# A change to a kernel

A Trainium2 kernel in raw Bass. Each change is traced through the code before it is run; then its result is given, and at the end why.

## The inputs

From the reference program:

~~~python
D_MODEL = 1024
BATCH = 1
SEQ = 512
DEPTH = 1
N_GROUPS = 4
GROUP_WIDTH = D_MODEL // N_GROUPS
HEAD_DIM = 64
GROUP_HEADS = GROUP_WIDTH // HEAD_DIM
CONV_CH = GROUP_WIDTH
CONV_WIDTH = 3
NSA_HEADS = GROUP_HEADS
CMP_LEN = 32
CMP_STRIDE = 16
SLC_LEN = 64
N_SLC = 16
WINDOW = 512
CMP_HIDDEN = GROUP_WIDTH
MLA_HEADS = GROUP_HEADS
Q_LORA = 3 * GROUP_WIDTH // 4
KV_LORA = GROUP_WIDTH // 2
NOPE_DIM = HEAD_DIM
ROPE_DIM = HEAD_DIM // 2
V_DIM = HEAD_DIM
ROPE_THETA = 10000.0
SB_HEADS = GROUP_HEADS
N_BUCKETS = 32
MAX_DISTANCE = 128
D_FF = 4 * D_MODEL
Q_BLOCK = 128
EPS = 1e-6
A_SIZES = [CONV_CH] * 3
NSA_SIZES = [NSA_HEADS * HEAD_DIM] + [HEAD_DIM] * 6 + [3 * NSA_HEADS]
MLA_SIZES = [Q_LORA, KV_LORA, ROPE_DIM]
SB_SIZES = [SB_HEADS * HEAD_DIM] * 3
IN_SIZES = A_SIZES + NSA_SIZES + MLA_SIZES + SB_SIZES
IN_COLS = sum(IN_SIZES)
f32 = jnp.float32
DEPTH_2 = 2
N_MIXERS = 2
CONV_WIDTH_2 = 31
HGRN_HEADS = 8
HGRN_DK = D_MODEL // HGRN_HEADS
CHUNK = 64
def setup_inputs(seed=0):
    out = dict(first_inputs(seed))
    for name, value in second_inputs(seed + 1).items():
        if name != "x":
            out[name + "_2"] = value
    return out
def setup_inputs(seed=0):
    import zlib
    import numpy as np
    out = dict(_drawn_inputs(seed))
    spreads = {}
    factors = {'conv_b': 6.911,
     'nsa_q_norm': 8.0,
     'nsa_k_norm': 8.0,
     'mla_q_a_norm': 7.399,
     'mla_kv_norm': 5.377,
     'mla_q_norm': 8.0,
     'mla_k_norm': 7.435,
     'out_norm_w': 3.776,
     'norm2_w': 3.689,
     'norm1_g_2': 6.578,
     'norm2_g_2': 9.257,
     'ada_b_2': 4.506,
     'conv_dw_b_2': 64.0,
     'conv_ln_g_2': 64.0,
     'conv_ln_b_2': 200.0,
     'hgrn_lb_logits_2': 8.0,
     'hgrn_gn_g_2': 26.929}
    for name, (base, spread) in spreads.items():
        noise = np.random.default_rng([zlib.crc32(name.encode()), seed]).standard_normal(out[name].shape)
        drawn = base * np.exp(spread * noise) if base else spread * noise
        out[name] = __import__('jax').numpy.asarray(drawn.astype(out[name].dtype))
    for name, factor in factors.items():
        out[name] = (out[name] * factor).astype(out[name].dtype)
    return out
~~~

## The kernel

This version passes the check below. Parts that the changes do not touch are left out, as marked.

~~~python
import math
from contextlib import ExitStack
import numpy as np
import concourse.bass as bass
from concourse import mybir
F32 = mybir.dt.float32
F32R = mybir.dt.float32r
I32 = mybir.dt.int32
BF16 = mybir.dt.bfloat16
ALU = mybir.AluOpType
ACT = mybir.ActivationFunctionType
AXX = mybir.AxisListType.X
S = 512
D = 1024
KC = 8
# ... lines 16 to 21 left out
NSPLIT = 2
# ... lines 23 to 34 left out
COFF = {}
# ... lines 36 to 39 left out
NCON = _o
# ... lines 41 to 69 left out
def interleave(*tasks):
    live = [[list(steps), n, 0] for steps, n in tasks]
    out = []
    while live:
        x = min(live, key=lambda v: (v[2] + 1) / v[1])
        x[2] += 1
        if x[0]:
            out += x[0].pop(0)
        else:
            live.remove(x)
    return out
def wide(v, *dims):
    return bass.AP(v.tensor, v.offset, [list(v.ap[0])] + [list(d) for d in dims])
class Engine:
# ... lines 84 to 86 left out
    def wait_ge(self, sem, value):
        if value > self.met.get(id(sem), 0):
            self.e.wait_ge(sem, value)
            self.met[id(sem)] = value
# ... lines 91 to 96 left out
    def load_table(self, func):
        want = TABLES.get(func)
        if want and self.table != want:
            self.table = want
            self.e.preload_act_table_set(want)
    def act(self, out, in_, func, **kw):
        self.load_table(func)
        return self.e.activation(out, in_, func, **kw)
class Names:
    pass
class Banks:
# ... lines 108 to 112 left out
        self.mm = 0
    def claim(self, key, b, readers=1, told=True):
        assert key not in self.of
        before = self.emptied[b]
        self.used[b] += told
        self.emptied[b] += readers
        self.of[key] = (b, self.used[b], self.emptied[b])
        return b, before
# ... lines 121 to 125 left out
    def full(self, key):
        b, n, _ = self.of[key]
        return self.full_[b], n
    def evac(self, key):
        b, _, n = self.of[key]
        return self.evac_[b], n
# ... lines 132 to 137 left out
def chunk(c, parts=4):
    return [[("w", c, q, parts)] for q in range(parts)]
def jobs(lo, hi):
    out = []
    for k in range(lo, hi + 3):
        turn = []
# ... lines 144 to 159 left out
    for at, step in more:
        turns[at].append(step)
    return turns
def mix_steps():
# ... lines 164 to 171 left out
    two = chunk(6) + chunk(7) + chunk(8) + chunk(9)
    two = behind(two, *((h + 2, ("rev", h)) for h in range(4)), *((h + 3, ("reve", h)) for h in range(4)), (8, ("t8add",)))
# ... lines 174 to 191 left out
    early, late = four + passes[:-9], passes[-9:]
# ... lines 193 to 196 left out
class Job:
    def __init__(self, k):
        self.k = k
        self.s, self.p, self.u = k % 2, k % 3, k % 4
        self.kind = "mla" if k < 16 else "sb" if k < 32 else "nsa"
# ... lines 202 to 204 left out
        self.h = r % 4
        self.n = 128 * (self.i + 1)
# ... lines 207 to 241 stand in the diff
NU = {"mix": 0, "ffn": 1, "conv": 2, "m0": 3, "hgrn": 4, "m1": 5, "final": 6}
HH = {n: 8 * i for i, n in enumerate(("mix", "wout", "ffn", "conv", "cout", "m0", "hgrn", "hout", "m1"))}
HL = {"mix": 0, "wout": 8, "ffn": 10, "conv": 18, "cout": 26, "m0": 34, "hgrn": 42, "hout": 50, "m1": 58}
HH_OUT = {c: n for n, c in enumerate(OUT_ORDER)}
FIRST = {"ffn": ("ffn1", 0), "conv": ("cin", 0), "m0": ("m01", 0), "hgrn": ("hin", 0), "m1": ("m11", 0)}
# ... lines 247 to 250 left out
def allocate(nc, ctx, a):
    P = Program()
    P.nc, P.a = nc, a
    def sb(name, shape, dt=F32, where=ctx):
        return where.enter_context(nc.sbuf_tensor(name, shape, dt))
    def sem(name):
        return ctx.enter_context(nc.semaphore(name))
    P.PS = [ctx.enter_context(nc.psum_tensor(f"ps{i}", [128, 512], F32)) for i in range(8)]
    P.own = {n: sem("own_" + n) for n in ("pe", "act", "dve", "sp")}
    Z = P.Z = Names()
    Z.full, Z.evac = [sem(f"full{b}") for b in range(8)], [sem(f"evac{b}") for b in range(8)]
    P.banks = Banks(Z.full, Z.evac)
    Z.x, Z.con, Z.mla, Z.ns, Z.oh, Z.sc, Z.sc2, Z.mask = (sem(n) for n in (
        "x_in", "con_in", "mla_in", "ns_in", "oh_in", "scr_out", "scr_in", "mask_in"))
    Z.cond_in = [sem(f"cond_in{i}") for i in range(2)]
    Z.ring = [sem(f"ring{i}") for i in range(NRAW)]
    Z.out = sem("stored")
    Z.whi, Z.wlo, Z.ada, Z.mod, Z.cw1, Z.cond = (sem(n) for n in (
        "w_hi", "w_lo", "ada_col", "mod", "cw1_used", "cond"))
    Z.sq, Z.acc, Z.rs, Z.xn, Z.hh, Z.hl = (sem(n) for n in ("sq", "acc", "rs", "xn", "hh", "hl"))
    Z.sqr, Z.fh, Z.fl = (sem(n) for n in ("hid", "hid_hi", "hid_lo"))
    (Z.kr, Z.sqm, Z.bsum, Z.inv, Z.lat, Z.rot, Z.qr, Z.rq, Z.sb, Z.kk, Z.t8, Z.zeros, Z.bl, Z.pa, Z.pd, Z.lg, Z.hs,
     Z.kc, Z.cl, Z.ce, Z.cp, Z.yasq, Z.yan, Z.gr, Z.yn, Z.gate) = (sem("m_" + n) for n in (
        "kr", "sqm", "bsum", "inv", "lat", "rot", "qr", "rq", "sb", "kk", "t8", "zeros", "bl", "pa", "pd", "lg", "hs",
        "kc", "cl", "ce", "cp", "yasq", "yan", "gr", "yn", "gate"))
# ... lines 276 to 283 stand in the diff
    P.hl = sb("hl", [128, KC, S], F32R)
    P.raw = [sb(f"raw{i}", [128, KC, QC]) for i in range(NRAW)]
    P.WH = [sb(f"wh{i}", [128, KC, QC], F32R) for i in range(NSPLIT)]
    P.WL = [sb(f"wl{i}", [128, KC, QC], F32R) for i in range(NSPLIT)]
    P.vec = sb("vec", [128, NVEC])
    P.con = sb("con", [128, 384])
    P.epst = sb("epst", [128, 1])
    P.mod = sb("mod", [128, 96])
    P.ag = sb("ag", [128, 32])
    P.R = sb("R", [128, S])
    P.ident, P.ones, P.bd = P.con[:, 0:128], P.con[:, 128:256], P.con[:, 256:384]
    P.sq = [sb(f"nrm_sq{i}", [128, S]) for i in range(2)]
    P.acc = sb("nrm_acc", [128, S])
    M = P.M = Names()
    with ExitStack() as ph:
        M.y = sb("my", [128, 4, 768], where=ph)
        M.vtok = sb("mvt", [128, 4, 384], where=ph)
        M.vml = sb("mvm", [128, 4, 256], where=ph)
        M.L = [sb(f"mL{i}", [128, S], where=ph) for i in range(2)]
        M.P = [sb(f"mP{i}", [128, S], where=ph) for i in range(2)] + [P.acc]
        M.PT = [sb(f"mPT{i}", [128, S], where=ph) for i in range(2)]
        M.st1 = sb("mst", [128, 16], where=ph)
        M.tA, M.tB = P.sq
        M.sqT = [sb(f"msq{i}", [128, S], where=ph) for i in range(2)]
        M.skT = [sb(f"msk{i}", [128, S], where=ph) for i in range(2)]
        M.T8 = sb("mT8", [128, 4, S], where=ph)
        M.qn = [sb(f"mqn{i}", [128, S], where=ph) for i in range(2)]
        M.ks = sb("mks", [128, S], where=ph)
        M.kw = sb("mkw", [128, S], where=ph)
        M.kc2 = [sb(f"mkc{i}", [128, S], where=ph) for i in range(2)]
        M.G = sb("mG", [128, 4, 12], where=ph)
        M.rel = sb("mrel", [32, 4], where=ph)
        M.cw2 = sb("mcw2", [128, 2, 2, 64], where=ph)
        M.vcz = sb("mvcz", [128, 4, 64], where=ph)
        M.hd = sb("mhd", [128, 2, 2, 32], where=ph)
        M.kcT = sb("mkcT", [128, 32], where=ph)
        M.sc = sb("msc", [128, 4, 16], where=ph)
        M.ms = sb("mms", [128, 128], where=ph)
        M.mc = sb("mmc", [128, S], where=ph)
        M.qh = sb("mqh", [128, 4, S], where=ph)
        M.kh = sb("mkh", [128, 4, S], where=ph)
        M.rq = sb("mrq", [128, 2, 16], where=ph)
        M.g96 = sb("mg96", [128, 1], where=ph)
        X = P.xT
        M.cs = X[:, 0:2, :].rearrange("p a b -> p (a b)")
        M.cos, M.sin = M.cs[:, 0:S], M.cs[:, S:2 * S]
        M.wq = X[:, 2:4, :]
        M.wkv = X[:, 4, :]
        M.cq = [X[:, 5, :], X[:, 6, :]]
        M.kv = X[:, 7, :]
        Xf = X[:, 0:3, :].rearrange("p a b -> p (a b)")
        M.C = [Xf[:, 0:S + 1], Xf[:, S + 1:2 * S + 2]]
        M.SQ = [M.tA, M.P[0], M.P[1], M.L[1]]
        M.kraw = M.L[0]
        M.rot = M.PT
        M.stage = M.sqT[0]
        M.junk = M.tB[:, 0:256]
        M.yf = M.y[:, :, :].rearrange("p a b -> p (a b)")
        M.oh = [M.yf[0:32, 512:1024], M.yf[0:32, 1536:1664]]
        M.rev = M.yf[:, 2304:2432]
        M.t8 = M.T8[0:4, 0:2, :].rearrange("p a b -> p (a b)")
        qf = M.qh[:, :, :].rearrange("p a b -> p (a b)")
        kf = M.kh[:, :, :].rearrange("p a b -> p (a b)")
        M.bl = [qf[:, 496 * x:496 * x + 496].rearrange("p (a b) -> p a b", a=16) for x in range(2)]
        M.PcT = qf[:, 992:1504]
        M.Lc, M.Ok, M.Pc = (kf[:, 512 * x:512 * x + 512].rearrange("p (a b) -> p a b", a=16) for x in range(3))
        M.hid = kf[0:31, 512:768]
        M.va, M.vb = kf[:, 1536:2048], qf[:, 1504:2018]
        M.ya = M.kc2
    P.scr = nc.dram_tensor("scr", [4, 640], F32).ap()
    P.F = {}
# ... lines 355 to 375 left out
    H = P.H = Names()
    with ExitStack() as ph:
        H.y = sb("hy", [128, 8, S], where=ph)
        H.msk = sb("hmsk", [128, 7, 128], I32, ph)
        H.W = [sb(f"hW{i}", [128, 4, S], where=ph) for i in range(2)]
        H.WB = sb("hWB", [128, 2, S], where=ph)
# ... lines 382 to 391 stand in the diff
        H.omlb = sb("homlb", [128, 8], where=ph)
    P.slabs = slab_list()
    P.index = {s: n for n, s in enumerate(P.slabs)}
    P.split_order = [n for n, s in enumerate(P.slabs) if s[0] in SPLIT_KINDS]
    P.split_pos = {n: p for p, n in enumerate(P.split_order)}
    P.spent = {}
    P.early = {name: P.split_pos[P.index[slab]] + 1 for name, slab in FIRST.items()}
    P.cw1_spent = {}
    return P
def V(P, name, i=0, n=1, p=128):
# ... lines 402 to 409 left out
def pieces(P, p, part=None):
# ... lines 411 to 414 left out
def diag(x):
# ... lines 416 to 432 left out
def pe_project(pe, P, key, slab, m, need, xh=None, xl=None, M=128, order=range(KC), bank=None, parts=1):
    Z, PS = P.Z, P.PS
    p = P.split_pos[P.index[slab]]
    xh = xh or (lambda k: P.hh[:, k, :])
    xl = xl or (lambda k: P.hl[:, k, :])
    b, before = P.banks.claim_mm(key) if bank is None else P.banks.claim(key, bank)
    wh, wl = P.WH[p % NSPLIT], P.WL[p % NSPLIT]
    c = slice(128 * m, 128 * m + M)
    out = PS[b][0:M, :]
    pe.wait_ge(Z.evac[b], before)
    pe.wait_ge(Z.wlo, p + 1)
    n = len(order)
    for i, k in enumerate(order):
        for w in need(k):
            pe.wait_ge(*w)
        pe.e.matmul(out, wh[:, k, c], xh(k), start=i == 0, stop=False)
        pe.e.matmul(out, wh[:, k, c], xl(k), start=False, stop=False)
        t = pe.e.matmul(out, wl[:, k, c], xh(k), start=False, stop=i == n - 1)
        if i == n - 1:
            t.then_inc(Z.full[b], 1)
            P.spent[p] = P.banks.full(key)
        elif (i + 1) % (n // parts) == 0:
            yield
    yield
def pe_whole(*args, **kw):
    for _ in pe_project(*args, **kw):
        pass
def pe_pair(a, b):
    for _ in zip(a, b):
        pass
def pe_row_sum(pe, P, name):
    Z, n = P.Z, NU[name] + 1
    b, before = P.banks.claim_mm(("row", name))
# ... lines 466 to 470 left out
    if name in FIRST:
        b, before = P.banks.claim(("idle", name), 7, readers=0, told=False)
        pe.wait_ge(Z.evac[b], before)
        for _ in range(6):
            pe.e.matmul(P.PS[b][:, 0:384], P.ones, P.con[:, :], start=True, stop=True)
def normed(P, name):
    return lambda k: [(P.Z.hl, HL[name] + k + 1)]
def pe_out(pe, P, name, need, begun=()):
# ... lines 479 to 487 left out
    Z, F, f = P.Z, P.F[name], 32 * ("ffn", "m0", "m1").index(name)
# ... lines 489 to 498 left out
def pe_mix(pe, P):
    Z, M, PS, banks = P.Z, P.M, P.PS, P.banks
    mm, tr = pe.e.matmul, pe.e.transpose
    ident, ones = P.ident, P.ones
    live = {}
    def take(key, b, readers=1, told=True):
        _, before = banks.claim(key, b, readers=readers, told=told)
        pe.wait_ge(Z.evac[b], before)
        return PS[b], b
    def take_mm(key):
        b, before = banks.claim_mm(key)
# ... lines 510 to 514 left out
    for step in MIX_STEPS:
        kind = step[0]
        if kind == "w":
            c, q, parts = step[1:]
# ... lines 519 to 522 left out
        elif kind == "lsum":
            o, _ = take("cq", 6, told=False)
# ... lines 525 to 528 left out
            o, _ = take("kv", 7, told=False)
# ... lines 530 to 552 left out
        elif kind == "nsum":
            u = "n" + str(step[1])
            o, _ = take(u, 5 + step[1], told=False)
            x = squares(u)
            mm(o[:, :], P.bd, x[:, :], start=True, stop=True).then_inc(Z.bsum, 1)
        elif kind == "ksum":
            u = "k" + str(step[1])
            o, _ = take(u, 2 + step[1], told=False)
# ... lines 561 to 571 left out
        elif kind == "tok":
# ... lines 573 to 575 left out
            pe.wait_ge(*banks.evac(("w", c)))
            for j in range(4):
                t = tr(o[:, j * p:(j + 1) * p], src[0:p, j * 128:(j + 1) * 128], ident[0:p, 0:p])
            t.then_inc(Z.full[b], 1)
        elif kind == "bias":
            pe.wait_ge(Z.ns, 48)
            pe.wait_ge(Z.oh, 48)
            for x, n in enumerate((512, 128)):
                o, b = take(("bias", x), 2 + x)
                mm(o[0:4, 0:n], M.rel[:, :], M.oh[x], start=True, stop=True).then_inc(Z.full[b], 1)
        elif kind == "rev":
            o, b = take(step, 7)
            pe.wait_ge(Z.sc2, 16)
            mm(o[:, :], M.rev, M.T8[:, step[1], :], start=True, stop=True).then_inc(Z.full[b], 1)
# ... lines 590 to 613 left out
        elif kind == "av":
            J = JOBS[step[1]]
            o, _ = take(step, 6)
# ... lines 617 to 646 left out
        elif kind == "cmpt":
            x = step[1]
            o, _ = take(step, 7)
# ... lines 650 to 665 left out
        elif kind == "kcs":
            o, _ = take("kcsum", 7, told=False)
# ... lines 668 to 724 left out
def pe_conv(pe, P):
    Z, C, PS, banks = P.Z, P.C, P.PS, P.banks
    mm = pe.e.matmul
# ... lines 728 to 731 left out
    for j in range(KC):
# ... lines 733 to 735 left out
        b, before = banks.claim(("tap", j), 4 + i)
# ... lines 737 to 744 left out
    _, before = banks.claim("mean", 2)
    pe.wait_ge(Z.evac[2], before)
# ... lines 747 to 749 left out
    mm(PS[2][:, :], P.ones, C.y[:, 7, :], start=False, stop=True).then_inc(Z.full[2], 1)
    _, before = banks.claim("var", 3, told=False)
    pe.wait_ge(Z.evac[3], before)
    for j in range(KC):
        pe.wait_ge(Z.var_sq, j + 1)
        mm(PS[3][:, :], P.ones, C.sg[j % 2][:, :], start=j == 0, stop=j == 7).then_inc(Z.var, 1)
# ... lines 756 to 762 stand in the diff
        nonlocal lvl
        lvl += 1
        return 2 + (lvl - 1) % 2
    for step in HGRN_STEPS:
# ... lines 767 to 783 stand in the diff
            pe.wait_ge(Z.evac[b], before)
            pe.wait_ge(Z.ds, h + 1)
            for j in range(4):
                s = slice(j * 128, (j + 1) * 128)
                t = mm(PS[b][:, s], H.kk[:, s], H.qs[h % 2][:, s], start=True, stop=True)
            t.then_inc(Z.full[b], 1)
        elif kind == "lv":
            h, l = step[1:]
            w = level_arrays(H, h, l)
            b, before = banks.claim(step, level_bank())
            pe.wait_ge(Z.evac[b], before)
# ... lines 795 to 801 left out
        elif kind == "x128":
            h, w = step[1], level_arrays(H, step[1], 7)
            b, before = banks.claim(step, level_bank())
# ... lines 805 to 810 left out
        elif kind == "x256":
            h, w = step[1], level_arrays(H, step[1], 8)
            for d in range(2):
                b, before = banks.claim(("x256", h, d), 6 - d)
                q0 = 256 * (1 - d)
                pe.wait_ge(Z.evac[b], before)
                pe.wait_ge(Z.up, 8 * h + 8)
                pe.wait_ge(Z.sw, 8 * h + 8)
                for x in range(2):
                    j = 2 * d + x
                    t = mm(PS[b][:, x * 256:(x + 1) * 256], w[:, K1, j * 128:(j + 1) * 128], w[:, Q1, q0:q0 + 256],
                           start=True, stop=True)
                t.then_inc(Z.full[b], 1)
        elif kind == "pv":
            h = step[1]
            _, before = banks.claim(step, 5)
            pe.wait_ge(Z.evac[5], before)
# ... lines 828 to 842 stand in the diff
                _, before = banks.claim(("ns", h // 4), 7, told=False)
                pe.wait_ge(Z.evac[7], before)
            pe.wait_ge(Z.os, h + 1)
            mm(PS[7][32 * g:32 * g + 32, :], P.ones[:, 0:32], H.tmp[:, :], start=True, stop=True).then_inc(Z.ns, 1)
        elif kind == "sc":
            h, g = step[1], step[1] % 4
            _, before = banks.claim(step, 6)
            pe.wait_ge(Z.evac[6], before)
# ... lines 851 to 853 left out
        elif kind == "hout":
            begun = [pe_project(pe, P, ("hout", c), ("hout", c // 2), c % 2, normed(P, "hout"), parts=8, bank=b)
# ... lines 856 to 875 left out
def act_split(act, P, p, part=None):
    if p >= len(P.split_order):
        return
    Z, n = P.Z, P.split_order[p]
# ... lines 880 to 884 left out
def act_slab(act, P, slab, part=None):
    p = P.split_pos[P.index[slab]] + 1
    if p not in P.early.values():
        act_split(act, P, p, part)
def act_copy(act, P, key, dst, part=slice(0, 128), cols=slice(0, 512)):
# ... lines 890 to 892 left out
def act_rsqrt(act, P, b, p, n, cols=slice(0, 512)):
# ... lines 894 to 898 left out
    Z, n = P.Z, NU[name]
# ... lines 900 to 914 left out
def act_rsqrt_of(act, P, key, p, n, cols=slice(0, 512)):
    P.ln_evac = P.banks.evac(key)[1]
    act_rsqrt(act, P, P.banks.bank(key), p, n, cols)
def act_norm(act, P, name, shift=None):
    Z = P.Z
# ... lines 920 to 937 left out
    Z, F, f = P.Z, P.F[name], 32 * ("ffn", "m0", "m1").index(name)
# ... lines 939 to 967 left out
        act.did(act.act(o, o, ACT.Ln, scale=1.0 / n, bias=P.epst[0:p, :]))
# ... lines 969 to 972 left out
def act_mix(act, P):
    Z, M, PS, banks = P.Z, P.M, P.PS, P.banks
# ... lines 975 to 980 left out
    for step in MIX_STEPS:
        kind = step[0]
        if kind == "w":
            c, q, parts = step[1:]
# ... lines 985 to 1201 left out
def act_conv(act, P):
    Z, C, PS, banks = P.Z, P.C, P.PS, P.banks
    def gate(j):
# ... lines 1205 to 1231 left out
def act_swap(act, P, h, l):
    Z, H, B = P.Z, P.H, 2 ** l
    if l:
        act.wait_ge(Z.up, 8 * h + l)
        act.wait_ge(*P.banks.full(("lv", h, l - 1)))
    else:
        act.wait_ge(Z.w, 2 * h + 2)
        if h:
            act.wait_ge(*P.banks.full(("x128", h - 1)))
    dst, src = level_arrays(H, h, l + 1)[:, 0:2, :], H.W[h % 2][:, K2:Q2 + 1, :]
    run = [[S, 2], [4 * B, 128 // B], [1, 2 * B]]
    act.act(wide(dst[:, 0, B:B + 1], *run), wide(src[:, 0, B:B + 1], *run), ACT.Copy).then_inc(Z.sw, 1)
def act_hgrn(act, P):
    Z, H, PS, banks = P.Z, P.H, P.PS, P.banks
    act.wait_ge(Z.lbd, 1)
    act.act(H.lb[:, :], H.lb[:, :], ACT.Sigmoid).then_inc(Z.lb, 1)
    for step in HGRN_STEPS:
# ... lines 1249 to 1257 stand in the diff
            b = banks.bank(key)
            act.wait_ge(*banks.full(key))
            if w == 0:
                if h >= 2:
                    act.wait_ge(*banks.full(("x256", h - 2, 1)))
                act.act(H.qs[i][:, :], PS[b][:, :], ACT.Sigmoid).then_inc(Z.qsig, 1)
            elif w in (1, 2):
                act.act(H.F[i][:, w - 1, :], PS[b][:, :], ACT.Sigmoid).then_inc(Z.f, 1)
# ... lines 1266 to 1285 stand in the diff
            if h:
                act.wait_ge(*banks.full(("pv", h - 1)))
            b = banks.bank(step)
            act.act(diag(H.AT), PS[b][:, :].rearrange("p (j t) -> p j t", j=4), ACT.Copy).then_inc(Z.evac[b], 1)
        elif kind == "lv":
            act_swap(act, P, *step[1:])
        elif kind == "x128":
# ... lines 1293 to 1295 left out
            act.act(wide(H.AT[:, 0, 128:129], [2 * S + 256, 2], [S - 128, 2], [1, 128]),
                    PS[b][:, :].rearrange("p (a x t) -> p a x t", a=2, x=2), ACT.Copy).then_inc(Z.evac[b], 1)
        elif kind == "x256":
            for d in range(2):
# ... lines 1300 to 1302 left out
                act.act(H.AT[:, 2 * d:2 * d + 2, q0:q0 + 256], PS[b][:, :].rearrange("p (x t) -> p x t", x=2),
                        ACT.Copy).then_inc(Z.evac[b], 1)
        elif kind == "pv":
            h = step[1]
            act.wait_ge(*banks.full(step))
            if h:
# ... lines 1309 to 1317 stand in the diff
            if n == 3:
                act.wait_ge(*banks.full(("sc", 3)))
# ... lines 1320 to 1326 stand in the diff
                act.wait_ge(Z.y7, 1)
            else:
                act.wait_ge(*banks.evac(("sc", h)))
            act.act(P.hh[:, h, :], H.y[:, h, :], ACT.Copy).then_inc(Z.hh, 1)
    act.load_table(ACT.Ln)
# ... lines 1332 to 1339 left out
    Z = P.Z
# ... lines 1341 to 1362 left out
def dve_split(dve, P, p, part=None):
    if p >= len(P.split_order):
        return
    Z, n = P.Z, P.split_order[p]
# ... lines 1367 to 1372 left out
def dve_slab(dve, P, slab, part=None):
    p = P.split_pos[P.index[slab]] + 1
    if p not in P.early.values():
        dve_split(dve, P, p, part)
def dve_sum_squares(dve, P, name, c):
    Z, n = P.Z, NU[name]
# ... lines 1379 to 1382 left out
def dve_norm(dve, P, name, gain, shift=None):
    Z, n = P.Z, NU[name]
# ... lines 1385 to 1412 left out
def dve_out(dve, P, name, after, gate=None):
# ... lines 1414 to 1418 left out
def dve_ffn(dve, P, name, after, gate=None):
    Z, F, f = P.Z, P.F[name], 32 * ("ffn", "m0", "m1").index(name)
# ... lines 1421 to 1459 left out
        for w, (gname, sc) in enumerate((("g1", 8), ("g2", 32))):
# ... lines 1461 to 1465 left out
def dve_mix(dve, P):
    Z, M, PS, banks = P.Z, P.M, P.PS, P.banks
# ... lines 1468 to 1472 left out
    for step in MIX_STEPS:
        kind = step[0]
        if kind == "w":
            c, q, parts = step[1:]
# ... lines 1477 to 1531 left out
        elif kind == "qk":
# ... lines 1533 to 1539 left out
            if J.soft:
# ... lines 1541 to 1554 left out
                if J.kind == "mla":
                    dve.wait_ge(*banks.evac(step))
                    dve.wait_ge(*banks.evac("rq"))
                    tt(low, low, M.rq[:, 0, 4 * J.h + J.i:4 * J.h + J.i + 1], ALU.mult).then_inc(Z.sb, 1)
            else:
                dve.wait_ge(Z.ns, 48)
                tt(PS[b][:, n - 128:n], PS[b][:, n - 128:n], M.ms[:, :], ALU.add).then_inc(Z.lg, 1)
        elif kind == "scan":
            J = JOBS[step[1]]
            n = J.n
            C, p = M.C[J.s], M.P[J.p][:, 0:n]
# ... lines 1566 to 1704 left out
def dve_conv(dve, P):
    Z, C, PS, banks = P.Z, P.C, P.PS, P.banks
# ... lines 1707 to 1709 left out
    def gate(j):
# ... lines 1711 to 1754 left out
    for j in range(KC + 1):
        if j < KC:
            tt(C.y[:, j, :], C.y[:, j, :], P.R[:, :], ALU.mult).then_inc(Z.yr, 1)
        if j:
            dve.wait_ge(Z.hh, HH["cout"] + j)
            tt(P.hl[:, j - 1, :], C.pr[(j - 1) % 2][:, :], P.hh[:, j - 1, :].bitcast(F32),
               ALU.subtract).then_inc(Z.hl, 1)
    dve_out(dve, P, "cout", "m0", lambda c: mcol(P, 0, 2, c))
def dve_hgrn(dve, P):
    Z, H, PS, banks = P.Z, P.H, P.PS, P.banks
    tt, ts, stt = dve.e.tensor_tensor, dve.e.tensor_scalar, dve.e.scalar_tensor_tensor
    dve.e.tensor_tensor(H.lb[:, :], V(P, "lb", 8, 8), V(P, "lb", 0, 8), ALU.subtract).then_inc(Z.lbd, 1)
    dve.wait_ge(Z.lb, 1)
    dve.did(ts(H.omlb[:, :], H.lb[:, :], -1.0, 1.0, ALU.mult, ALU.add))
    def step_up(h, l):
        B, n = 2 ** l, S >> l
        w, now, new = H.W[h % 2], level_arrays(H, h, l), level_arrays(H, h, l + 1)
        off = S - (S >> (l - 1)) if l else 0
        f = H.T[:, :, off:off + n] if l else H.F[h % 2][:, :, :]
        if l:
            dve.wait_ge(Z.up, 8 * h + l)
            dve.wait_ge(*banks.full(("lv", h, l - 1)))
        elif h:
            dve.wait_ge(*banks.full(("x128", h - 1)))
        dve.settle()
        tt(outer(new[:, K1, :], B), outer(now[:, K1, :], B), totals(f, n, 1, 0, 1, 1, B), ALU.mult)
        t = tt(outer(new[:, Q1, :], B), outer(now[:, Q1, :], B), totals(f, n, 1, 1, 1, 0, B), ALU.mult)
        if l < 7:
            dve.wait_ge(Z.sw, 8 * h + l + 1)
            tt(inner(w[:, K2, :], B), inner(now[:, K1, :], B), totals(f, n, 0, 1, 3, 0, B), ALU.mult)
            t = tt(inner(w[:, Q2, :], B), inner(now[:, Q1, :], B), totals(f, n, 0, 0, 3, 1, B), ALU.mult)
        t.then_inc(Z.up, 1)
        if l < 7:
            tv = f.rearrange("p d (n two) -> p d n two", two=2)
            to = off + n if l else 0
            dve.did(tt(H.T[:, :, to:to + n // 2], tv[:, :, :, 0], tv[:, :, :, 1], ALU.mult))
    def place(h, l):
        b = banks.bank(("lv", h, l))
        dve.wait_ge(*banks.full(("lv", h, l)))
        dve.wait_ge(*banks.evac(("diag", h)))
        dve.wait_ge(Z.mask, 16)
        if l:
            dve.wait_ge(*banks.evac(("lv", h, l - 1)))
        dve.e.copy_predicated(diag(H.AT), wide(H.msk[:, l, :], [0, 4], [1, 128]),
                              PS[b][:, :].rearrange("p (j t) -> p j t", j=4)).then_inc(Z.evac[b], 1)
    for step in HGRN_STEPS:
# ... lines 1801 to 1809 stand in the diff
            b = banks.bank(key)
            if w == 0:
                dve.wait_ge(Z.qsig, h + 1)
                tt(H.qs[i][:, :], H.qs[i][:, :], PS[b][:, :], ALU.mult).then_inc(Z.evac[b], 1)
            elif w in (1, 2):
# ... lines 1815 to 1824 left out
                   ALU.mult).then_inc(Z.w, 1)
                if w == 2:
# ... lines 1827 to 1833 stand in the diff
            h, l = step[1:]
            step_up(h, l)
            if l:
                place(h, l - 1)
# ... lines 1838 to 1847 stand in the diff
            else:
                dve.wait_ge(Z.rs, RS["y7"])
                stt(y, PS[5][:, :], V(P, "gn", h), P.R[:, :], ALU.mult, ALU.mult).then_inc(Z.evac[5], 1)
                dve.wait_ge(*banks.evac(("pv", 7)))
                tt(y, y, H.sg[i][:, :], ALU.mult).then_inc(Z.y7, 1)
        elif kind == "sc":
# ... lines 1854 to 1856 left out
            dve.wait_ge(*banks.evac(("pv", h)))
# ... lines 1858 to 1867 left out
    Z = P.Z
# ... lines 1869 to 1889 left out
def sync_program(e, P):
    sp = Engine(e, P.own["sp"])
    Z, M, C, H, a, banks = P.Z, P.M, P.C, P.H, P.a, P.banks
    dma = sp.e.dma_start
# ... lines 1894 to 1903 left out
        kind, i = P.slabs[n]
        dma(P.raw[n % NRAW][:, :, :], a[kind][i]).then_inc(Z.ring[n % NRAW], 16)
    def shifts(j):
# ... lines 1907 to 1910 left out
        for g in range(4):
            for s in range(4):
                dma(C.u4[i][32 * s:32 * s + 32, g, :],
                    C.u[i][32 * g:32 * g + 32, s:s + S + 4 * NG - 4]).then_inc(Z.u4[i], 16)
    def con(name, n):
        return a["con"][:, COFF[name]:COFF[name] + n]
    dma(P.con[:, :], a["con"][:, 0:384]).then_inc(Z.con, 16)
    dma(P.vec[:, :], a["vec"]).then_inc(Z.con, 16)
    for c in range(KC):
        dma(P.xT[:, c, :], a["xT"][c]).then_inc(Z.x, 16)
    for n in range(NRAW):
        slab(n)
    dma(M.ms[:, :], con("ms", 128)).then_inc(Z.ns, 16)
    dma(M.rel[:, :], a["rel"]).then_inc(Z.ns, 16)
    dma(M.cw2[:, :, :, :], a["cw2"]).then_inc(Z.ns, 16)
    dma(M.rev, con("rev", 128)).then_inc(Z.oh, 16)
    dma(M.oh[0], a["con"][0:32, COFF["oh"]:COFF["oh"] + 512]).then_inc(Z.oh, 16)
    dma(M.oh[1], a["con"][0:32, COFF["oh"] + 512:COFF["oh"] + 640]).then_inc(Z.oh, 16)
    dma(M.mc[:, 384:512], con("mc", 128)).then_inc(Z.mla, 16)
    sp.wait_ge(Z.xn, 8)
    dma(M.cs, con("cos", 2 * S)).then_inc(Z.mla, 16)
    dma(M.wq, a["wq"]).then_inc(Z.mla, 16)
    dma(M.wkv, a["wkv"]).then_inc(Z.mla, 16)
    for n in range(NRAW, len(P.slabs)):
        if P.slabs[n - NRAW] == ("win", 10):
            sp.wait_ge(Z.pd, 16)
            for c in range(KC):
                dma(P.xT[:, c, :], a["xT"][c]).then_inc(Z.x, 16)
# ... lines 1939 to 1963 left out
def build(nc, a):
    with ExitStack() as ctx:
        P = allocate(nc, ctx, a)
        block = ctx.enter_context(nc.Block())
        @block.tensor
        def _(e):
            tensor_program(e, P)
        @block.scalar
        def _(e):
            scalar_program(e, P)
        @block.vector
        def _(e):
            vector_program(e, P)
        @block.sync
        def _(e):
            sync_program(e, P)
def _cols(w, c):
    r = w.shape[0] // 1024
    return np.ascontiguousarray(
        w.reshape(r, 8, 128, c, 256).transpose(0, 3, 2, 1, 4).reshape(r * c, 128, 8, 256))
# ... lines 1984 to 1988 left out
def constants():
    con = np.zeros((128, NCON), np.float32)
# ... lines 1991 to 1998 left out
    con[:, COFF["cos"]:COFF["cos"] + 512] = np.tile(np.cos(ang), (8, 1))
    con[:, COFF["sin"]:COFF["sin"] + 512] = np.tile(np.concatenate([-np.sin(ang), np.sin(ang)]), (4, 1))
# ... lines 2001 to 2008 left out
def lay(x):
# ... lines 2010 to 2014 left out
    ab, ac, au, nq, kc, vc, ks, vs, kw, vw, ng, cq, ckv, kr, sq, sk, sv = (
        w[:, o[i]:o[i + 1]] for i in range(17))
    sw = np.concatenate([kr[:, 16:], kr[:, :16]], 1)
# ... lines 2018 to 2026 left out
    f["ffn1"] = _cols(g["ffn_w1"][0], 16)
    f["ffn2"] = _cols(g["ffn_w2"][0], 4)
    f["m01"] = _cols(g["mlp_w1_2"][0], 16)
    f["m02"] = _cols(g["mlp_w2_2"][0], 4)
    f["m11"] = _cols(g["mlp_w1_2"][1], 16)
    f["m12"] = _cols(g["mlp_w2_2"][1], 4)
    ci = g["conv_w_in_2"][0].reshape(1024, 2, 8, 128).transpose(0, 2, 1, 3).reshape(1024, 2048)
# ... lines 2034 to 2040 stand in the diff
    f["c"] = np.ascontiguousarray(g["c_2"])
    vec = np.zeros((128, NVEC), np.float32)
    def put(name, v, i=0):
        vec[:v.shape[0], VOFF[name] + i:VOFF[name] + i + v.shape[1]] = v
    def cols(v):
        return v.reshape(-1, 128).T
# ... lines 2047 to 2099 left out
~~~

## The check

Each version is built for the chip and then run in the instruction-level simulator with its race detector on. The run must end, and the outputs must be finite and agree with the reference within bounds. A version can fail by a data race, a semaphore race, a deadlock, NaN or inf, wrong values, a read of memory that it has not written, or a refusal by the build. The simulator fills memory that was never written with NaN and refuses most reads of bytes that still belong to an earlier tile.

## Change 1, to the kernel above

~~~diff
--- before.py
+++ after.py
@@ -207,35 +207,34 @@
         self.soft = self.kind != "sb"
 JOBS = [Job(k) for k in range(64)]
 def hgrn_steps():
-    def project(h):
-        return [[("h", h, w, q)] for w in range(5) for q in range(8)]
-    def attend(h):
-        return ([[("diag", h)]] + [[("lv", h, l)] for l in range(7)] +
-                [[("x128", h)], [("x256", h)], [("pv", h)]])
-    early = []
-    for h in range(7):
-        turn = [("scs", 3)] if h == 0 else [("sc", h + 3)] if h < 4 else []
-        early += [turn + [("part", h), ("ho", 0, h), ("ho", 1, h)], [("ho", 2, h), ("ho", 3, h)]]
-    early[0].insert(0, ("hout",))
-    scales = [[("scs", 4)]] + [[("sc", h)] for h in range(4)]
-    def merged(h):
-        turns, steps, held = project(h + 1), [], []
-        for step, n in ((("diag", h), 0), (("lv", h, 0), 4), (("lv", h, 1), 4), (("lv", h, 2), 4), (("lv", h, 3), 4),
-                        (("lv", h, 4), 4), (("lv", h, 5), 4), (("lv", h, 6), 4), (("x128", h), 4), (("x256", h), 3),
-                        (("pv", h), 2), (("ns", h), 3)):
-            steps.append([step] + held)
+    def project(h, *which):
+        return [[("h", h, w, q)] for w in which for q in range(8)]
+    def scores(h):
+        return [("diag", h)] + [("lv", h, l) for l in range(7)] + [("x128", h), ("x256", h), ("pv", h)]
+    def merged(h, more):
+        turns, steps, held = project(h, 3) + project(h + 1, 0, 1, 2), [], [("g", h, 2)]
+        for step, n in zip([None] + scores(h) + [("ns", h)], (4, 1, 4, 3, 3, 3, 3, 3, 3, 2, 2, 1, 0)):
+            steps.append(([step] if step else []) + held)
             held = []
             for _ in range(n):
                 steps.append(turns.pop(0))
                 _, g, w, q = steps[-1][0]
-                if q == 7:
+                if q == 7 and (g, w) != (h + 1, 2):
                     held = [("g", g, w)]
-        return steps + [held]
-    out = [x for turns in zip(project(0)[0:8], project(0)[8:16]) for t in turns for x in t] + [("g", 0, 0), ("g", 0, 1)]
-    out += [x for w in range(2, 5) for t in project(0)[8 * w:8 * w + 8] + [[("g", 0, w)]] for x in t]
+        return interleave((steps, len(steps)), *([(more, 8)] if more else []))
+    out = [("v", 0, 0), ("v", 0, 1), ("v", 1, 0), ("v", 1, 1)]
+    out += [x for w in range(3) for t in project(0, w) + [[("g", 0, w)] if w < 2 else []] for x in t]
     for h in range(7):
-        out += interleave((merged(h), 52), *([(scales, 8)] if h == 4 else []))
-    return out + interleave((attend(7), 13), (early, 17)) + [("part", 7)]
+        out += merged(h, [[("scs", 4)]] + [[("sc", g)] for g in range(4)] if h == 4 else [])
+    begun = [[("ho", c, h), ("ho", c + 1, h)] for h in range(7) for c in (0, 2)]
+    parts = [[("part", h)] for h in range(4)] + [[("sc", h), ("part", h)] for h in range(4, 7)]
+    last = scores(7)
+    gate = [x for t in project(7, 3) for x in t]
+    out += gate[:4] + [("g", 7, 2)] + last[:1] + gate[4:] + [("g", 7, 3), ("hout",), ("scs", 3)] + last[1:2]
+    out += parts[0] + parts[1] + last[2:3] + begun[0] + parts[2] + begun[1] + last[3:4] + begun[2] + parts[3] + begun[3]
+    out += last[4:5] + begun[4] + parts[4] + last[5:6] + begun[5] + parts[5] + last[6:7] + begun[6] + parts[6]
+    out += last[7:8] + begun[7] + last[8:9] + begun[8] + last[9:10] + begun[9] + last[10:11] + begun[10]
+    return out + [("y7",)] + [x for t in begun[11:] for x in t] + [("part", 7)]
 HGRN_STEPS = hgrn_steps()
 RS = {n: i + 1 for i, n in enumerate((
     "mix", "ffn", "conv", "var", "m0", "hgrn", "sc0", "sc4", "y7", "m1", "final"))}
@@ -276,8 +275,8 @@
     (Z.dg, Z.y, Z.ysum, Z.yc, Z.var_sq, Z.var, Z.yr, Z.ys, Z.taps) = (sem("c_" + n) for n in (
         "dg", "y", "ysum", "yc", "var_sq", "var", "yr", "ys", "taps_in"))
     Z.u4 = [sem(f"c_shifts_in{i}") for i in range(2)]
-    (Z.qsig, Z.f, Z.w, Z.gsig, Z.ds, Z.up, Z.os, Z.ns, Z.y7, Z.lbd, Z.lb, Z.sw) = (sem("h_" + n) for n in (
-        "qsig", "f", "w", "gsig", "ds", "up", "os", "ns", "y7", "lbd", "lb", "sw"))
+    (Z.vw, Z.qsig, Z.f, Z.w, Z.gsig, Z.ds, Z.up, Z.os, Z.ns, Z.y7, Z.lbd, Z.lb, Z.sw) = (sem("h_" + n) for n in (
+        "values_half", "qsig", "f", "w", "gsig", "ds", "up", "os", "ns", "y7", "lbd", "lb", "sw"))
     Z.xo, Z.eps = sem("x_out"), sem("eps")
     P.xT = sb("xT", [128, KC, S])
     P.hh = sb("hh", [128, KC, S], F32R)
@@ -382,10 +381,8 @@
         H.F = [sb(f"hF{i}", [128, 2, S], where=ph) for i in range(2)]
         H.T = sb("hT", [128, 2, S], where=ph)
         H.qs = [sb(f"hq{i}", [128, S], where=ph) for i in range(2)]
-        H.vt = [sb(f"hv{i}", [128, 4, 128], where=ph) for i in range(2)]
         H.sg = [sb(f"hs{i}", [128, S], where=ph) for i in range(2)]
         H.tmp = sb("htmp", [128, S], where=ph)
-        H.tv = sb("htv", [128, S], where=ph)
         H.kk = sb("hkk", [128, S], where=ph)
         H.AT = sb("hA", [128, 4, S], where=ph)
         H.lb = sb("hlb", [128, 8], where=ph)
@@ -756,7 +753,7 @@
     pe_out(pe, P, "cout", normed(P, "cout"))
 def pe_hgrn(pe, P):
     Z, H, PS, banks = P.Z, P.H, P.PS, P.banks
-    mm, tr = pe.e.matmul, pe.e.transpose
+    mm = pe.e.matmul
     live = {}
     lvl = 0
     def level_bank():
@@ -767,17 +764,34 @@
         kind = step[0]
         if kind == "h":
             h, w, q = step[1:]
-            c = 5 * h + w
+            c = 4 * h + w
             if q == 0:
-                live[c] = pe_project(pe, P, ("h", h, w), ("hin", c // 2), c % 2, normed(P, "hgrn"), parts=8)
+                live[c] = pe_project(pe, P, ("h", h, w), ("hin", 4 + c // 2), c % 2, normed(P, "hgrn"), parts=8)
             next(live[c])
-            if w == 3 and q == 7:
-                _, before = banks.claim(("vT", h), 4)
-                pe.wait_ge(Z.evac[4], before)
-                pe.wait_ge(*banks.evac(("h", h, 3)))
+        elif kind == "v":
+            x, half = step[1:]
+            p = P.split_pos[P.index[("hin", 2 * x + half)]]
+            wh, wl = (w[p % NSPLIT][:, :, :].rearrange("p (k two) c -> p k (two c)", two=2) for w in (P.WH, P.WL))
+            if half == 0:
                 for j in range(4):
-                    t = tr(PS[4][:, j * 128:(j + 1) * 128], H.tv[:, j * 128:(j + 1) * 128], P.ident)
-                t.then_inc(Z.full[4], 1)
+                    _, before = banks.claim(("v", x, j), 2 + j)
+                    pe.wait_ge(Z.evac[2 + j], before)
+            pe.wait_ge(Z.wlo, p + 1)
+            for i, j in [(i, j) for i in range(4) for j in range(4)] if half == 0 else \
+                    [(i, j) for j in range(4) for i in range(4)]:
+                k, tok = 4 * half + i, slice(128 * j, 128 * j + 128)
+                for w in normed(P, "hgrn")(k):
+                    pe.wait_ge(*w)
+                mm(PS[2 + j][:, :], P.hh[:, k, tok], wh[:, i, :], start=k == 0, stop=False)
+                mm(PS[2 + j][:, :], P.hl[:, k, tok], wh[:, i, :], start=False, stop=False)
+                t = mm(PS[2 + j][:, :], P.hh[:, k, tok], wl[:, i, :], start=False, stop=k == 7)
+                if k == 7:
+                    t.then_inc(Z.full[2 + j], 1)
+            if half == 0:
+                t.then_inc(Z.vw, 1)
+                P.spent[p] = (Z.vw, x + 1)
+            else:
+                P.spent[p] = banks.full(("v", x, 3))
         elif kind == "diag":
             h = step[1]
             b, before = banks.claim(step, level_bank())
@@ -828,15 +842,15 @@
             pe.wait_ge(*banks.evac(("lv", h, 6)))
             pe.wait_ge(*banks.evac(("x256", h, 0)))
             pe.wait_ge(*banks.evac(("x256", h, 1)))
-            pe.wait_ge(*banks.evac(("vT", h)))
+            pe.wait_ge(*banks.evac(("v", h // 4, 3)))
             for j in range(4):
-                t = mm(PS[5][:, :], H.vt[h % 2][:, j, :], H.AT[:, j, :], start=j == 0, stop=j == 3)
+                t = mm(PS[5][:, :], H.y[:, h, 128 * j:128 * j + 128], H.AT[:, j, :], start=j == 0, stop=j == 3)
             t.then_inc(Z.full[5], 1)
-            if h == 7:
-                _, before = banks.claim("y7", 6)
-                pe.wait_ge(Z.evac[6], before)
-                pe.wait_ge(Z.os, 8)
-                mm(PS[6][:, :], P.ones, H.tmp[:, :], start=True, stop=True).then_inc(Z.full[6], 1)
+        elif kind == "y7":
+            _, before = banks.claim("y7", 6)
+            pe.wait_ge(Z.evac[6], before)
+            pe.wait_ge(Z.os, 8)
+            mm(PS[6][:, :], P.ones, H.tmp[:, :], start=True, stop=True).then_inc(Z.full[6], 1)
         elif kind == "ns":
             h, g = step[1], step[1] % 4
             if g == 0:
@@ -1249,9 +1263,9 @@
         kind = step[0]
         if kind == "h":
             h, w, q = step[1:]
-            i, c = h % 2, 5 * h + w
+            i, c = h % 2, 4 * h + w
             if q == 0 and c % 2 == 0:
-                act_slab(act, P, ("hin", c // 2))
+                act_slab(act, P, ("hin", 4 + c // 2))
             if q < 7:
                 continue
             key = ("h", h, w)
@@ -1266,20 +1280,20 @@
                 k = by_side(H.W[i], K1, K2) if w == 1 else by_side(H.W[i], K2, K1)
                 act.act(k, even_odd(PS[b][:, :]), ACT.Sigmoid,
                         scale=-1.0).then_inc(Z.evac[b], 1)
-            elif w == 3:
-                if h:
-                    act.wait_ge(*banks.full(("vT", h - 1)))
-                act.act(H.tv[:, :], PS[b][:, :], ACT.Copy).then_inc(Z.evac[b], 1)
-                act.wait_ge(*banks.full(("vT", h)))
-                if h >= 2:
-                    act.wait_ge(*banks.full(("pv", h - 2)))
-                act.act(H.vt[i][:, :, :], PS[4][:, :].rearrange("p (j d) -> p j d", j=4), ACT.Copy).then_inc(Z.evac[4], 1)
             else:
                 if h >= 2:
                     act.wait_ge(*banks.evac(("pv", h - 2)))
                 act.act(H.sg[i][:, :], PS[b][:, :], ACT.Sigmoid).then_inc(Z.gsig, 1)
                 if h == 7:
                     act.load_table(ACT.Ln)
+        elif kind == "v":
+            x, half = step[1:]
+            act_slab(act, P, ("hin", 2 * x + half))
+            if half:
+                for j in range(4):
+                    act.wait_ge(*banks.full(("v", x, j)))
+                    act.act(H.y[:, 4 * x:4 * x + 4, 128 * j:128 * j + 128],
+                            PS[2 + j][:, :].rearrange("p (h d) -> p h d", h=4), ACT.Copy).then_inc(Z.evac[2 + j], 1)
         elif kind == "diag":
             h = step[1]
             act.wait_ge(*banks.full(step))
@@ -1309,9 +1323,11 @@
                 act.wait_ge(Z.ns, h)
             act.act(H.tmp[:, :], PS[5][:, :], ACT.Square).then_inc(Z.os, 1)
             if h == 7:
-                act.wait_ge(*banks.full("y7"))
-                act.wait_ge(*banks.full(("sc", 6)))
-                act_rsqrt_of(act, P, "y7", 128, 128)
+                act.load_table(ACT.Ln)
+        elif kind == "y7":
+            act.wait_ge(*banks.full("y7"))
+            act.wait_ge(*banks.full(("sc", 6)))
+            act_rsqrt_of(act, P, "y7", 128, 128)
         elif kind == "scs":
             n = step[1]
             act.wait_ge(Z.ns, 4 if n == 4 else 7)
@@ -1320,7 +1336,7 @@
             act_rsqrt_of(act, P, ("ns", 0 if n == 4 else 1), 32 * n, 128)
         elif kind == "hout":
             act_slab(act, P, ("hout", 0))
-            act.wait_ge(*banks.full(("h", 7, 4)))
+            act.wait_ge(*banks.full(("h", 7, 3)))
         elif kind == "part":
             h = step[1]
             if h == 7:
@@ -1801,9 +1817,11 @@
         kind = step[0]
         if kind == "h":
             h, w, q = step[1:]
-            c = 5 * h + w
+            c = 4 * h + w
             if q == 3:
-                dve_slab(dve, P, ("hin", c // 2), c % 2)
+                dve_slab(dve, P, ("hin", 4 + c // 2), c % 2)
+        elif kind == "v":
+            dve_slab(dve, P, ("hin", 2 * step[1] + step[2]))
         elif kind == "g":
             h, w = step[1:]
             i, key = h % 2, ("h", h, w)
@@ -1827,7 +1845,7 @@
                     if h:
                         dve.wait_ge(*banks.full(("diag", h - 1)))
                     tt(H.kk[:, :], W[:, K1, :], W[:, K2, :], ALU.add).then_inc(Z.ds, 1)
-            elif w == 4:
+            elif w == 3:
                 dve.wait_ge(Z.gsig, h + 1)
                 tt(H.sg[i][:, :], H.sg[i][:, :], PS[b][:, :], ALU.mult).then_inc(Z.evac[b], 1)
         elif kind == "lv":
@@ -1838,10 +1856,11 @@
         elif kind == "x128":
             step_up(step[1], 7)
             place(step[1], 6)
-        elif kind == "ns" or step == ("pv", 7):
-            h, i = step[1], step[1] % 2
+        elif kind in ("ns", "y7"):
+            h = 7 if kind == "y7" else step[1]
+            i = h % 2
             y = H.y[:, h, :]
-            dve.wait_ge(*banks.evac(("h", h, 4)))
+            dve.wait_ge(*banks.evac(("h", h, 3)))
             if h < 7:
                 dve.wait_ge(Z.os, h + 1)
                 stt(y, PS[5][:, :], V(P, "gn", h), H.sg[i][:, :], ALU.mult, ALU.mult).then_inc(Z.evac[5], 1)
@@ -2034,7 +2053,9 @@
     f["cin"] = _cols(ci, 8)
     f["cout"] = _cols(g["conv_w_out_2"][0], 4)
     hi = g["hgrn_w_in_2"][0].reshape(1024, 5, 8, 128).transpose(0, 2, 1, 3).reshape(1024, 5120)
-    f["hin"] = _cols(hi, 20)
+    hi = hi.reshape(1024, 8, 5, 128)
+    hv = hi[:, :, 3].reshape(2, 4, 128, 2, 512).transpose(3, 0, 2, 1, 4).reshape(4, 128, 8, 256)
+    f["hin"] = np.concatenate([hv, _cols(np.ascontiguousarray(hi[:, :, [0, 1, 2, 4]]).reshape(1024, 4096), 16)])
     f["hout"] = _cols(g["hgrn_w_out_2"][0], 4)
     ada = g["ada_w_2"].transpose(0, 2, 1).reshape(48, 2, 128, 1024).transpose(0, 2, 1, 3)
     f["ada"] = np.ascontiguousarray(ada.reshape(48, 128, 8, 256))
~~~

### Trace

1. Hunks in order.
 - `hgrn_steps`: new order; "v" and "y7" steps; four projections per head, w=3 now the gate.
 - Semaphore `Z.vw` added. `H.vt` and `H.tv` removed, so later H buffers move down 4 or 6 KiB.
 - `pe_hgrn`: transpose gone; "v" claims banks 2..5 and reads slabs hin 0..3; projections read slab 4+c//2; `pv` reads `H.y`; "y7" becomes its own step.
 - `act_hgrn`: w==3 transpose copies removed; "v" copies into `H.y`; "y7" split off; the `hout` wait is renamed.
 - `dve_hgrn`: slab indices, gate at w==3, "y7".
 - Host `hin` layout: four value slabs plus sixteen.

2. Host layout. `hi[:, :, 3]` is (1024, 8, 128). It becomes (half 2, i 4, p 128, x 2, c 512), and transpose (3,0,2,1,4) gives (x, half, p, i, c), reshaped to (4,128,8,256). Slab 2x+half row p holds i*512+c. The kernel view `"p (k two) c -> p k (two c)"` recovers [p, i, 512]. Row block k=4*half+i matches `k = 4 * half + i`. The rest is [0,1,2,4] per head, 4096 columns, 16 slabs. c=4h+w selects slab 4+c//2, half c%2; h=7,w=3 gives c=31, slab 19. The total stays 20.

3. Value matmul. Output is `hh[:,k,tok].T @ wh[:,i,:]`, [128 tokens, 512 = 4 heads x 128], one full bank. All three split products appear. `start=k == 0` occurs once per bank, at half 0, and stop at k=7, half 1. No other matmul touches banks 2..5 between halves, since steps v00, v01 are adjacent. The operands are both F32R, as in `pe_project`.

4. Is the copy in the layout that `pv` wants? ACT writes `H.y[:, 4x:4x+4, 128j:128j+128]` from "(h d)", so H.y[t, head, 128j+d] is the value of token 128j+t. `pv` takes `H.y[:, h, 128 * j:128 * j + 128]` as [tokens, d] against `H.AT[:, j, :]`. This equals what the old transposed `H.vt` held. Heads 0..3 come from x=0, 4..7 from x=1, so every byte is written before a read.

5. Slab handover. `act_slab` for hin n splits n+1. v00 reaches hin 1, which is in `P.early`, so it is skipped. v01 splits hin 2 into the buffer of hin 0. `P.spent` for hin 0 is (Z.vw,1), attached to the last matmul of half 0 (i=3, j=3); the Trainium skill's TensorE page says matmuls complete in program order, so that increment covers all sixteen pairs. v10 splits hin 3 after full of ("v",0,3), the last group since j is outer there. v11 splits hin 4 after Z.vw 2. ("h",0,0) splits hin 5 after full ("v",1,3). h=7, w=2 (c=30) splits hout 0; `hout` splits hout 1 after full ("h",7,3). In the half-1 loop k=7 carries the full increment and Z.vw is not touched. The bodies of the split functions are left out.

6. Can v10 deadlock? PE waits evac[2..5] for v0. ACT at v01 first splits hin 2 (needs Z.vw 1, already issued), then copies four banks whose full counts come from v01. DVE at v01 splits the low part of hin 2. Nothing there depends on v10.

7. Does overwriting `H.y` race? DVE at ns h writes `H.y[:, h, :]` after `dve.wait_ge(Z.os, h + 1)`; ACT raises it after full of pv h, hence after PE read the values. For h=7, DVE waits `Z.rs` of y7, which follows full y7, which follows Z.os 8. PE reads after `banks.evac(("v", h // 4, 3))`; the other three copies precede it on ACT, whose queue is strict FIFO, and banks 2..4 of x=1 are also waited on by later claims: diag and level take 2 and 3. `H.y` aliasing the earlier phase: ACT writes it only after full of v, which follows every normed(k), thus after m0's output is summed. The exact F allocation is left out.

8. `merged` counts. Turns are 8+24=32. Counts (4,1,4,3x6,2,2,1,0) sum to 32 over 13 entries: None, diag, lv0..6, x128, x256, pv, ns. h=0: g(0,2), gate q0..3, diag, q4, lv0, q5..7 and (1,0,q0), then lv1 with g(0,3). (1,0) ends after lv3, so g(1,0) rides lv4; (1,1) ends in lv5's group, g(1,1) rides lv6; (1,2,q7) follows pv and its g is held for the next head. The final `held` is empty, so nothing is dropped. g(7,2) appears in the tail after gate[:4].

9. Do projection banks starve? Printed code hides `claim_mm`; with two alternating banks, (h+1,1) needs evac of (h,3), given by g(h,3) at lv1, earlier. (h+1,2) needs (h+1,0), released by g at lv4, earlier. (h,3) needs (h,1), released by ACT's sigmoid at q7. Each release depends only on earlier PE steps.

10. Single and double buffers. `H.kk` for h waits full diag(h-1). `H.qs` waits full x256(h-2,1), and F and W follow in ACT order. `H.sg[i]` waits evac pv(h-2), and gate(h) now runs in head h, before ns h, whose wait is `banks.evac(("h", h, 3))`. `H.tmp` waits Z.ns h. These orders stand under the new interleaving.

11. h=4 extras. scs 4 needs Z.ns 4, met by ns 3 in merged(3). sc 0..3 land around turns 11 to 28 of 45, before x256(4), so bank 6 claims are in order and each has an evacuation ahead.

12. Tail. PE: gate q0..3, diag 7, gate q4..7, hout, scs 3, lv0, parts 0 and 1, lv1, begun[0]. ("h",7,3) is fully read before ACT's `hout` wait lets part 0 overwrite `hh`. begun[2m] and begun[2m+1] serve k=m: begun[4] (k=2) follows part 2, begun[6] (k=3) follows part 3, begun[8] (k=4) follows part 4, begun[10] (k=5) follows part 5, begun[12] (k=6) follows part 6. All fourteen are emitted: 0..10, then 11 onward. Each generator advances seven of eight parts.

13. y7. Bank 6 sequence is sc 4, 5, 6, x256(7,0), y7; evac of each precedes. ACT y7 waits full y7 and full sc 6 before rewriting `P.R`. DVE y7 then uses PS[5], and part 7 waits `Z.y7`. begun[10] between pv and y7 needs only part 5. ACT loads Ln after the last sigmoid, and `act` calls `load_table` ahead of every activation, so no sigmoid meets a wrong table.

14. Leftovers: `H.vt`, `H.tv`, `tr`, ("vT", h) have no printed user left. One added semaphore is a small growth, and SBUF shrinks.

15. Weighing: no printed line gives a fault. The riskiest new access is `H.y` as value store and later output; it is closed by `dve.wait_ge(Z.os, h + 1)` and `pe.wait_ge(*banks.evac(("v", h // 4, 3)))`. Remaining risk sits in unseen bank choices for hout and in phase aliasing. The forecast is that the version passes.

Verdict before the run: it passes the check (chance of passing: 86 in 100).

### Result

The version failed with a data race.

~~~text
RaceCondition: Single-core race (core 0)
READ(hW0) without proper synchronization with prior op WRITE(hW0) which is DVE instruction #1197, but this READ is only synchronized with DVE instructions through #1196.
Prior Instruction I-13881 : DVE TensorTensor wait:S[own_dve]>=214 out=[dt.float32@hW0_set+512:[[2048, 128], [1025, 2], [2, 256]]] in=[dt.float32@hq0_set:[[512, 128], [1, 2], [2, 256]], dt.float32@hF0_set+512:[[1024, 128], [1, 2], [2, 256]]] op=AluOpType.mult  update:S[h_w]++1
Current Instruction I-13886 : DVE TensorTensor out=[dt.float32@hWB_set+512:[[1024, 128], [4, 128], [3, 2]]] in=[dt.float32@hW0_set+512:[[2048, 128], [4, 128], [3, 2]], dt.float32@hF0_set+513:[[1024, 128], [4, 128], [-511, 2]]] op=AluOpType.mult 
~~~

## Trying a fix

The message names DVE alone. Instruction #1197 multiplies `hq0` by `hF0` into `hW0`, Q1 even columns and Q2 odd ones, and raises `h_w`: it is g(h,2). I-13886 is the `Q1` product of `step_up(h, 0)`, reading `hW0` into `hWB`; its DVE synchronisation ends at #1196. `step_up` has no wait on `Z.w` at l=0. For h above 0 the wait on `Z.os` at `ns` of the previous head used to cover it: g(h,2) rode `lv` 6 of the previous head, before `step_up(h - 1, 7)` raised `Z.up`, for which PE waits at x256, ahead of `pv`. For h=0 the low half of a later weight slab likely carried the order. `held = [("g", h, 2)]` at the head of `merged`, and g(7,2) in the tail, now put the product of heads 1 to 7 after `step_up(h - 1, 7)` and that wait; for head 0 its place is unchanged, but lv0 now comes before the gate's g. The reader must wait for both products of its head, as `act_swap` does with `2 * h + 2`; waiting there cures every head and keeps the new order.

~~~diff
--- before.py
+++ after.py
@@ -1791,6 +1791,8 @@
             dve.wait_ge(Z.up, 8 * h + l)
             dve.wait_ge(*banks.full(("lv", h, l - 1)))
-        elif h:
-            dve.wait_ge(*banks.full(("x128", h - 1)))
+        else:
+            dve.wait_ge(Z.w, 2 * h + 2)
+            if h:
+                dve.wait_ge(*banks.full(("x128", h - 1)))
         dve.settle()
         tt(outer(new[:, K1, :], B), outer(now[:, K1, :], B), totals(f, n, 1, 0, 1, 1, B), ALU.mult)
~~~

Each head raises `Z.w` twice, at w=1 and w=2, so `2 * h + 2` is reached exactly by the product in question, which precedes the wait in DVE order; no deadlock can come of it. The wait on x128(h-1) stays and still guards `H.WB`. No memory or bank changes. What remains is a second order that the old schedule gave by accident, in left-out lines or in the new tail, which the first race hid. Chance of passing: 80 in 100.

The patched version failed with a data race.

~~~text
PsumBankConflict: PSUM bank conflict (core 0): PE WRITE(ps7) and the earlier Activation READ(ps7) both use PSUM bank 7, partitions 96-127, and nothing orders them: the earlier instruction is Activation instruction #743 and engine PE is only synchronized with Activation instructions through #740. Two engines may not access one 2048-byte PSUM bank within the same 32-partition quadrant at the same time, reads included and whether or not their bytes overlap (here partitions 0-127 on Activation and 96-127 on PE): the bank is one single-ported RAM per partition and the hardware does not arbitrate. On trn2 the NEFF runs to completion and NRT reports TRAINIUM_NC_ERROR_TYPE_PSUM_COLLISION (NRT_EXEC_COMPLETED_WITH_ERR, code 1004), a colliding read can return corrupted data and a colliding Activation or DVE write is mostly dropped; measured for every pairing of a PE write, an Activation read or write and a DVE read or write in one block, clean across quadrants and across banks. Order the two with a semaphore wait, or put them on different banks. (neuron-cc's scheduler fences such pairs, in a pa
~~~

### A second try, on top of the first

The `hW0` race is gone; a second fault that it hid now shows. In bank 7, PE writes partitions 96-127: `ns` of head 3, g=3. The Activation read of 0-127, #743, is likely `scs` 4, with 32*4 partitions, and ran before that write. Its wait, `Z.ns` at 4, never held it: `allocate` binds `Z.ns` to `ns_in`, then again to `h_ns`, so the three DMAs of the mix phase leave that one semaphore at 48. The waits `Z.ns, h` and 7 are empty as well. The old order put later projections between `ns` 3 and `scs` 4, whose full counts covered it; change 1 puts `ns` last in `merged` and `scs` 4 about five steps on, before (4, 3) is full. The repair must give the sums of heads their own count from zero, which mends all three waits.

~~~diff
--- before.py
+++ after.py
@@ -276,5 +276,5 @@
         "dg", "y", "ysum", "yc", "var_sq", "var", "yr", "ys", "taps_in"))
     Z.u4 = [sem(f"c_shifts_in{i}") for i in range(2)]
-    (Z.vw, Z.qsig, Z.f, Z.w, Z.gsig, Z.ds, Z.up, Z.os, Z.ns, Z.y7, Z.lbd, Z.lb, Z.sw) = (sem("h_" + n) for n in (
+    (Z.vw, Z.qsig, Z.f, Z.w, Z.gsig, Z.ds, Z.up, Z.os, Z.nsum, Z.y7, Z.lbd, Z.lb, Z.sw) = (sem("h_" + n) for n in (
         "values_half", "qsig", "f", "w", "gsig", "ds", "up", "os", "ns", "y7", "lbd", "lb", "sw"))
     Z.xo, Z.eps = sem("x_out"), sem("eps")
@@ -858,5 +858,5 @@
                 pe.wait_ge(Z.evac[7], before)
             pe.wait_ge(Z.os, h + 1)
-            mm(PS[7][32 * g:32 * g + 32, :], P.ones[:, 0:32], H.tmp[:, :], start=True, stop=True).then_inc(Z.ns, 1)
+            mm(PS[7][32 * g:32 * g + 32, :], P.ones[:, 0:32], H.tmp[:, :], start=True, stop=True).then_inc(Z.nsum, 1)
         elif kind == "sc":
             h, g = step[1], step[1] % 4
@@ -1321,5 +1321,5 @@
             act.wait_ge(*banks.full(step))
             if h:
-                act.wait_ge(Z.ns, h)
+                act.wait_ge(Z.nsum, h)
             act.act(H.tmp[:, :], PS[5][:, :], ACT.Square).then_inc(Z.os, 1)
             if h == 7:
@@ -1331,5 +1331,5 @@
         elif kind == "scs":
             n = step[1]
-            act.wait_ge(Z.ns, 4 if n == 4 else 7)
+            act.wait_ge(Z.nsum, 4 if n == 4 else 7)
             if n == 3:
                 act.wait_ge(*banks.full(("sc", 3)))
~~~

`ns` raises `Z.nsum` once for each of heads 0 to 6. `pv` of head h waits for h, `scs` 4 for 4 and `scs` 3 for 7, and the needed `ns` steps come earlier in the list each time, so no wait can hang. The mix phase keeps `ns_in`, already allocated, so the semaphore total is unchanged. A left-out use in this phase would still pass at 48. The likelier risk is another order lost in the tail. Chance of passing: 80 in 100.

The patched version passed the check.

The run confirms both cures in the simulator (the patched version was not run on a chip). The message showed only bank 7; the `pv` wait and the wait for 7 were mended with it, and no run tests either alone. Try 1 takes the low half of a later weight slab as the cover for head 0, but the lines that decide it are not all printed, so that link is a guess. Nothing of change 1 is given up. Renaming the mix phase's `Z.ns` would serve too.

## Why change 1 failed

The first rule, from the message: queue order on DVE does not order a read after a write. In the old order lv0 of head 0 followed diag directly, but sixteen projection turns and then the gate's `g(0,4)`, with its `dve.wait_ge(Z.gsig, h + 1)`, came first. The new one leaves five turns, and the gate's `g(0,3)` comes only after lv1. The old cover was likely indirect, through such waits; the deciding lines are not all printed.

The second rule, from the second message: two engines may not use one PSUM bank in the same quadrant unless something orders them. A wait for at least a count does not hold for the increment that it is meant for when other increments have already met it.

Chip: the Trainium skill's VectorE page says DRAIN does not make a same-engine read-after-write safe, but also that one intervening DVE op removed the measured staleness. The `H.kk` sum and the K1 product stand between here, so harm is unclear (not run).

The trace in hindsight. Step 10 went wrong. It listed waits for `H.kk`, `H.qs`, `H.sg` and `H.tmp`, dismissed F and W with "follow in ACT order", and closed with "These orders stand under the new interleaving". DVE's own write of W and its read in `step_up` were never paired, though `act_swap` waits for `Z.w` at l=0. Step 8 had listed g(0,2) ahead of lv0 and g(0,3) at lv1, without comparing the old order, where the gate's g came before lv0.

Steps 10 and 11 also erred on `Z.ns`, which `allocate` assigns twice. "scs 4 needs Z.ns 4, met by ns 3" is false, as the DMA increments already meet it, and the `H.tmp` wait held nothing back. The kernel before the change had this too and passed, since its order kept a later projection's full count between `ns` 3 and `scs` 4. The patched version counts the sums on `Z.nsum`. Step 15's "no printed line gives a fault" is therefore false: both assignments of `Z.ns`, its DMA increments and its waits are printed.

To carry over. When a schedule change moves a write and a later read of the same buffer, on one engine or on two, look for a wait before the read that cannot pass until the write has completed, be it on the writer's own semaphore or through other engines. Check also that no other increments of that semaphore can meet the wait, as happens when a name is assigned twice and both uses then share one semaphore.
